# A change to a kernel

A Trainium2 kernel in raw Bass. Each change is traced through the code before it is run; then its result is given, and at the end why.

## The inputs

From the reference program:

~~~python
D_MODEL = 1024
BATCH = 1
SEQ = 512
DEPTH = 2
DEC_BATCH = 1
DEC_SEQ = 64
PAST_LEN = 512
CHUNK = 64
NORM_EPS = 1e-6
GLA_HEADS = 4
GLA_DV = D_MODEL // 2 // GLA_HEADS
GLA_DK = GLA_DV // 2
GLA_K = GLA_HEADS * GLA_DK
GLA_V = GLA_HEADS * GLA_DV
GLA_LR = 16
GLA_GATE_NORMALIZER = 16.0
RWKV_N = 64
RWKV_C = D_MODEL // 2
RWKV_HEADS = RWKV_C // RWKV_N
RWKV_W_LR = 64
RWKV_A_LR = 64
RWKV_G_LR = 128
RWKV_GN_EPS = 64e-5
GLA_COLS = 2 * GLA_K + 2 * GLA_V + GLA_LR
RWKV_COLS = 3 * RWKV_C + RWKV_W_LR + RWKV_A_LR + RWKV_G_LR
IN_COLS = GLA_COLS + RWKV_COLS
MIX_WIDTH = GLA_V + RWKV_C
D_FF = 2816
CONV_W = 3
kernel_name = 'hymba_gla_rwkv7_convffn_stream_step'
_drawn_inputs = setup_inputs
def setup_inputs(seed: int = 0) -> dict:
    key = jax.random.key(seed)
    ks = jax.random.split(key, 30)
    f32 = jnp.float32
    def nrm(k, shape, s):
        return jax.random.normal(k, shape, f32) * s
    return {
        'x_prompt': nrm(ks[0], (BATCH, SEQ, D_MODEL), 1.0),
        'x_sample': nrm(ks[1], (DEC_BATCH, DEC_SEQ, D_MODEL), 1.0),
        'state_gla': nrm(ks[2], (DEPTH, DEC_BATCH, GLA_HEADS, GLA_DK, GLA_DV), 0.1),
        'state_rwkv': nrm(ks[3], (DEPTH, DEC_BATCH, RWKV_HEADS, RWKV_N, RWKV_N), 0.1),
        'state_rwkv_shift': nrm(ks[4], (DEPTH, DEC_BATCH, RWKV_COLS), 1.0),
        'cache_ffn_conv': nrm(ks[5], (DEPTH, DEC_BATCH, CONV_W - 1, D_FF), 1.0),
        'norm_mix': 1.0 + nrm(ks[6], (DEPTH, D_MODEL), 0.02),
        'w_in': nrm(ks[7], (DEPTH, D_MODEL, IN_COLS), D_MODEL ** -0.5),
        'gla_gate_w2': nrm(ks[8], (DEPTH, GLA_LR, GLA_K), GLA_LR ** -0.5),
        'gla_gate_b': nrm(ks[9], (DEPTH, GLA_K), 0.1),
        'gla_norm_w': 1.0 + nrm(ks[10], (DEPTH, GLA_DV), 0.02),
        'rwkv_mu': jax.random.uniform(ks[11], (DEPTH, RWKV_COLS), f32),
        'rwkv_w0': nrm(ks[12], (DEPTH, RWKV_C), 0.5),
        'rwkv_w2': nrm(ks[13], (DEPTH, RWKV_W_LR, RWKV_C), 0.1),
        'rwkv_a0': nrm(ks[14], (DEPTH, RWKV_C), 0.1),
        'rwkv_a2': nrm(ks[15], (DEPTH, RWKV_A_LR, RWKV_C), 0.1),
        'rwkv_g2': nrm(ks[16], (DEPTH, RWKV_G_LR, RWKV_C), RWKV_G_LR ** -0.5),
        'rwkv_k_k': 0.85 + nrm(ks[17], (DEPTH, RWKV_C), 0.05),
        'rwkv_k_a': 1.0 + nrm(ks[18], (DEPTH, RWKV_C), 0.05),
        'rwkv_r_k': nrm(ks[19], (DEPTH, RWKV_HEADS, RWKV_N), 0.1),
        'rwkv_ln_w': 1.0 + nrm(ks[20], (DEPTH, RWKV_C), 0.02),
        'rwkv_ln_b': nrm(ks[21], (DEPTH, RWKV_C), 0.01),
        'w_out': nrm(ks[22], (DEPTH, MIX_WIDTH, D_MODEL), MIX_WIDTH ** -0.5),
        'norm_ffn': 1.0 + nrm(ks[23], (DEPTH, D_MODEL), 0.02),
        'ffn_w_up': nrm(ks[24], (DEPTH, D_MODEL, 2 * D_FF), D_MODEL ** -0.5),
        'ffn_conv_w': nrm(ks[25], (DEPTH, CONV_W, D_FF), CONV_W ** -0.5),
        'ffn_conv_b': nrm(ks[26], (DEPTH, D_FF), 0.01),
        'ffn_w_down': nrm(ks[27], (DEPTH, D_FF, D_MODEL), D_FF ** -0.5),
        'norm_final': 1.0 + nrm(ks[28], (D_MODEL,), 0.02),
    }
def setup_inputs(seed=0):
    import zlib
    import numpy as np
    out = dict(_drawn_inputs(seed))
    spreads = {}
    factors = {'gla_norm_w': 4.079,
     'rwkv_k_k': 14.052,
     'rwkv_ln_w': 5.299,
     'rwkv_ln_b': 21.455,
     'ffn_conv_b': 6.909,
     'norm_final': 7.498}
    for name, (base, spread) in spreads.items():
        noise = np.random.default_rng([zlib.crc32(name.encode()), seed]).standard_normal(out[name].shape)
        drawn = base * np.exp(spread * noise) if base else spread * noise
        out[name] = __import__('jax').numpy.asarray(drawn.astype(out[name].dtype))
    for name, factor in factors.items():
        out[name] = (out[name] * factor).astype(out[name].dtype)
    return out
~~~

## The kernel

This version passes the check below. Parts that the changes do not touch are left out, as marked.

~~~python
from contextlib import ExitStack
import concourse.bass as bass
from concourse import mybir
F32 = mybir.dt.float32
F32R = mybir.dt.float32r
BF16 = mybir.dt.bfloat16
ALU = mybir.AluOpType
ACT = mybir.ActivationFunctionType
P = 128
D = 1024
SEQ = 512
DEC = 64
DEPTH = 2
TOK = SEQ + DEC
C = 64
# ... lines 16 to 21 left out
RC, RN = 512, 64
NP = RC // P
# ... lines 24 to 31 left out
PARTS = (2, 4, 4, 4, 4, 4)
# ... lines 33 to 43 left out
ROWS_A, ROWS_B = {}, {}
# ... lines 45 to 50 left out
NA = _n
# ... lines 52 to 86 left out
def slots(g):
    return slice(g % 2 * max(PARTS), g % 2 * max(PARTS) + PARTS[g])
PE_D = ["P1", "P6", "P2", "P7", "P3"]
AC_D = ["A11", "S2", "S3", "S4", "S1"]
AC_C = ["b", "v", "c"]
SUMS = ["S1", "S2", "S3", "S4"]
DV_L = ["S2", "S3", "S4", "S1"]
DV_U = ["c11", "c22", "g22", "u12"]
SLOT = dict(A12=0, A22=1)
T1, T2, T3, T4 = range(4)
# ... lines 97 to 103 stand in the diff
AC_B = ["Zc", "Yc", "Z1", "U"]
DV_B = ["Z", "W", "Sa", "St"]
DV_A = ["Y"]
PE_G = ["scores", "out", "state"]
AC_G = ["tok", "oE", "oO"]
DV_G = ["scm", "Sa", "Sg"]
PE_Y = ["ymean", "yvar"]
# ... lines 111 to 124 left out
def program(nc, x_prompt, x_sample, state_gla, state_rwkv, state_rwkv_shift, cache_ffn_conv,
# ... lines 126 to 129 left out
    with ExitStack() as ctx:
# ... lines 131 to 156 left out
        w2a2 = sb("w2a2", [P, RC])
# ... lines 158 to 172 left out
        T = [Tall[:, i, :] for i in range(4)]
# ... lines 174 to 197 left out
        tok = [t[:, :, 0:6 * C].rearrange("p x (a h t) -> p x a h t", a=3, h=2) for t in tokens_of]
        gv = [t[:, :, 6 * C:8 * C] for t in tokens_of]
        DET = [cut([P, 2, 2, 3, C]) for _ in range(2)]
        Tf = [cut([P, NP, C]) for _ in range(2)]
        Z, Z1, W, U = (cut([P, NP, C]) for _ in range(4))
        Sraw = W
        Zc, Yc = (cut([P, NP, C]) for _ in range(2))
        St = cut([P, NP, C])
# ... lines 206 to 211 stand in the diff
        stat = work[:, 4864:4864 + NP * 2 * C]
        squares = stat.rearrange("p (a t) -> p a t", t=2 * C)
        xg = work[:, 0:KT * TOK].rearrange("p (k t) -> p k t", t=TOK)
        nsq = [T[i][:, 0:TOK] for i in range(2)]
        nacc = T[2][:, 0:TOK]
        with ExitStack() as s2:
            hh = sb("hh", [P, 2 * max(PARTS), TOK], F32R, s2)
# ... lines 219 to 242 left out
        with ExitStack() as s2:
            xin = sb("xin", [P, 5, D], scope=s2)
        yout = xin
        RW = sb("RW", [P, RT + 2 * NP, TOK])
        R, KK, KA = RW[:, 0:RT], RW[:, RT:RT + NP], RW[:, RT + NP:RT + 2 * NP]
        cum = sb("cum", [P, NP, NCH * CP])
        with_ident = sb("G", [P, C + GT * TOK])
        ident2 = with_ident[:, 0:C]
# ... lines 251 to 255 left out
        PS = [ctx.enter_context(nc.psum_tensor(f"ps{i}", [P, 1024], F32)) for i in range(4)]
        def bank(b):
            return PS[b // 2][:, 512 * (b % 2):512 * (b % 2) + 512]
        gr = [bank(0), bank(1)]
        tk = [bank(2), bank(3)]
# ... lines 261 to 266 left out
        A = dict(A11=half_raw[0][:, 0], A12=half_raw[0][:, 1], A21=half_raw[1][:, 0], A22=half_raw[1][:, 1])
# ... lines 268 to 294 left out
        def pair3(ap, n=C):
            return ap.rearrange("p (a b) -> p a b", b=n)
        def pcol(name, j=0, n=1):
            at, _ = ROWS_A[name] if name in ROWS_A else (NA + ROWS_B[name][0], 0)
            return par[:, at + j:at + j + n]
        def gain(c, k):
            at = c // 2 + (c % 2) * DEPTH if c < 2 * DEPTH else 2 * DEPTH
# ... lines 302 to 334 left out
        pe_f, ac_f, dv_f, po_f = sem("pe_f"), sem("ac_f"), sem("dv_f"), sem("po_f")
# ... lines 336 to 370 left out
        def _(sp):
            def load(s, k, dst, src):
                sp.wait_ge(w_lo[s], k)
                sp.dma_start(dst, src).then_inc(w_loaded[s], 16)
# ... lines 375 to 377 left out
            def x_block(b):
                t0, w = BLOCKS[b]
                src = x_sample[0] if b == 0 else x_prompt[0, t0 - DEC:t0 - DEC + w, :]
                sp.dma_start(xin[0:w, b, :], src).then_inc(x_loaded[b], 16)
# ... lines 382 to 387 left out
            for l in range(0, DEPTH):
                def rows(name, src):
                    t, o, n = (rows_a, *ROWS_A[name]) if name in ROWS_A else (rows_b, *ROWS_B[name])
                    sp.dma_start(t[o:o + n, :], src).then_inc(rows_loaded, 16)
                for it in range(0, RT // 2):
# ... lines 393 to 395 left out
                    if it == 0:
# ... lines 397 to 412 left out
                        sp.dma_start(w2a2[0:64, :], rwkv_w2[l]).then_inc(small_loaded, 16)
                        sp.dma_start(w2a2[64:128, :], rwkv_a2[l]).then_inc(small_loaded, 16)
# ... lines 415 to 479 left out
            for n in range(len(Y_ACT)):
                for done, (b, half) in ((y_act, Y_ACT[n]), (y_dve, Y_DVE[n])):
                    t0, w = BLOCKS[b]
                    cc = slice(half * HALF, (half + 1) * HALF)
                    dst = y_sample[0, :, cc] if b == 0 else y_prompt[0, t0 - DEC:t0 - DEC + w, cc]
                    sp.wait_ge(done, n + 1)
                    sp.dma_start(dst, yout[0:w, b, cc]).then_inc(y_stored, 16)
# ... lines 487 to 490 left out
        def _(po):
# ... lines 492 to 546 left out
            for l in range(0, DEPTH):
# ... lines 548 to 560 left out
                def stage(j):
# ... lines 562 to 565 left out
                    else:
                        po.wait_ge(pe_f, nth(PE_F, l * NCH + j - 1, "tok"))
# ... lines 568 to 573 left out
                def start_inverse(j):
                    n = l * NCH + j
                    for X, N in ((0, "A"), (1, "B")):
                        po.wait_ge(dv_f, nth(DV_F, n, "E"))
                        e.tensor_tensor(DET[1][:, X, :, 1, :], DET[0][:, X, :, 0, :],
                                        ident2[:, :].unsqueeze(1).broadcast_to([P, 2, C]), ALU.add).then_inc(po_f, 1)
# ... lines 580 to 587 left out
                def finish_y(g):
# ... lines 589 to 591 left out
                    e.tensor_tensor(R[:, 0:4, cc], R[:, 0:4, cc], BV[:, :, cc], ALU.add).then_inc(po_y, 1)
# ... lines 593 to 628 left out
        def _(pe):
# ... lines 630 to 654 left out
            def dense(s, k, hi, lo, kts, ready=None, first=0, step=1, spare=False):
                pe.wait_ge(w_lo[s], k + 1)
                pe.wait_ge(psum_free[s], k)
                for kt in range(kts):
                    if ready is not None:
                        pe.wait_ge(ready, first + step * (kt + 1))
# ... lines 661 to 699 left out
            for l in range(0, DEPTH):
# ... lines 701 to 780 left out
                def turn_state(src, out):
                    for p in range(NP):
                        for hp in range(2):
                            h = slice(64 * hp, 64 * hp + 64)
                            mm = e.matmul(out[h, p * C:(p + 1) * C], src[h, p, :], ident2[h, :], start=True, stop=True)
                    mm.then_inc(st_pe, 1)
                HEADS = (slice(0, C), slice(C, 2 * C))
                def all_four(X):
                    for hp in range(2):
                        for q in range(2):
                            yield hp, q, 2 * X + q, HEADS[hp], HEADS[q]
                def front(sem_, order, j, name):
                    pe.wait_ge(sem_, nth(order, l * NCH + j, name))
                back = glas = front
                def gram(j):
                    cc = bass.ds(j * C, C)
                    if j > 0:
                        front(dv_f, DV_F, j - 1, "L5B")
                    if j > 0 and j != 2:
                        back(ac_b, AC_B, j - 1, "Zc")
                    for X in range(2):
                        for b in range(2):
                            at = (2 * X + b) * P
                            for hp, q, p, own, tok_half in all_four(X):
                                src = R[own, 4 + p, cc] if b else KA[own, p, cc]
                                e.matmul(gr[hp][tok_half, at:at + P], src, RW[own, p:p + RT + 1:RT, cc], start=True, stop=True)
                        for hp, q, p, own, tok_half in all_four(X):
                            mm = e.matmul(tk[hp][tok_half, 384 + X * C:384 + (X + 1) * C], KK[own, p, cc], KA[own, p, cc],
                                          start=True, stop=True)
                    mm.then_inc(pe_f, 1)
                def tokens(j):
                    front(po_s, PO_S, j, "gv")
                    front(dv_f, DV_F, j, "D")
                    for a in range(3):
                        for X in range(2):
                            mm = e.transpose(tk[X][:, a * P:(a + 1) * P],
                                             staged[:, a, 2 * X:2 * X + 2, :].rearrange("p q t -> p (q t)"), ident[:, :])
                    for q in range(2):
# ... lines 819 to 846 stand in the diff
                        for X in range(2):
                            n = 2 * hp + X
                            yield n, hp, X, out[:, n * C:(n + 1) * C]
                def carried(i):
                    cc = bass.ds(i * C, C)
                    front(ac_f, AC_F, i, "L4B")
                    if i == 0:
# ... lines 854 to 856 left out
                    for X in range(2):
                        for hp, q, p, own, tok_half in all_four(X):
                            mm = e.matmul(gr[hp][tok_half, X * C:(X + 1) * C], KK[own, p, cc], St[own, p, :],
                                          start=True, stop=True)
                    mm.then_inc(pe_b, 1)
                def carried_y(i):
# ... lines 863 to 866 left out
                    for p in range(NP):
                        for h in HEADS:
                            mm = e.matmul(gb[h, p * C:(p + 1) * C], St[h, p, :], R[h, p, cc], start=True, stop=True)
                    mm.then_inc(pe_b, 1)
                def solve_z(i):
                    front(ac_f, AC_F, i, "tok")
                    front(dv_f, DV_F, i, "MB")
# ... lines 874 to 876 left out
                    for n, hp, X, o in solved(zb):
                        for h in HEADS:
                            mm = e.matmul(o[h], EK[i % 2][h, hp, X, 1, C:2 * C], tok[i % 2][h, X, 2, hp, :],
                                          start=True, stop=True)
                    mm.then_inc(pe_b, 2 if i == 1 else 1)
                def solve_z1(i):
                    back(dv_b, DV_B, i, "Z")
                    front(dv_f, DV_F, i, "L5B")
                    for n, hp, X, o in solved(zb[:, 256:512]):
                        for h in HEADS:
                            mm = e.matmul(o[h], Tf[i % 2][h, n, :], Z[h, n, :], start=True, stop=True)
                    mm.then_inc(pe_b, 2 if i == 1 else 1)
                def solve_z2(i):
                    back(ac_b, AC_B, i, "Z1")
                    for n, hp, X, o in solved(zb):
                        for h in HEADS:
                            mm = e.matmul(o[h], EK[i % 2][h, hp, X, 0, C:2 * C], Z1[h, n, :], start=True, stop=True)
                    mm.then_inc(pe_b, 1)
                def solve_u(i):
                    back(dv_b, DV_B, i, "W")
                    for n, hp, X, o in solved(zb[:, 256:512]):
                        for h in HEADS:
                            mm = e.matmul(o[h], Tf[i % 2][h, n, :], W[h, n, :], start=True, stop=True)
                    mm.then_inc(pe_b, 1)
                def outputs(i):
                    back(ac_b, AC_B, i, "U")
                    for X in range(2):
                        for hp, q, p, own, tok_half in all_four(X):
                            e.matmul(out_banks[own, q, X * C:(X + 1) * C], tok[i % 2][tok_half, X, 2, hp, :],
# ... lines 906 to 909 left out
                    for X in range(2):
                        at = (2 + X) * C
                        for hp, q, p, own, tok_half in all_four(X):
                            e.matmul(out_banks[own, q, at:at + C], tok[i % 2][tok_half, X, 1, hp, :],
# ... lines 914 to 1001 left out
                def chunk_mean(i, out, src):
                    return e.matmul(pair3(out), mean64[:, :], src, start=True, stop=True).then_inc(pe_e, 1)
# ... lines 1004 to 1113 left out
                def product(f, name, out, fresh):
# ... lines 1115 to 1214 left out
        def _(ac):
# ... lines 1216 to 1222 left out
            def split(s, k, width=KT * P):
                ac.wait_ge(w_loaded[s], 16 * k + 16)
                e.activation(whi[s][:, 0:width], raw[s][:, 0:width], ACT.Copy).then_inc(w_hi[s], 1)
# ... lines 1226 to 1229 left out
            def scaled_hi(c, k):
                e.activation(xh[:, k, :], x[:, k, :], ACT.Copy, scale=gain(c, k)).then_inc(n_hi, 1)
# ... lines 1232 to 1235 left out
            def spare_split(k):
                ac.wait_ge(w_loaded[0], 16 * k + 16)
                e.activation(spare_hi[:, :], raw[0][:, 0:KT * P], ACT.Copy).then_inc(w_hi[0], 1)
            def mix_hi(l, it):
                ac.wait_ge(xm_done, (l * FH + it + 1) * 4)
                e.activation(Xhi[:, :, it], xmix[:, :, :], ACT.Copy).then_inc(xm_hi, 1)
            def added(l, pair, c, width, after, rows=False, ready=False, mix=False):
                for k in range(KT):
# ... lines 1244 to 1249 left out
                    if c is not None:
# ... lines 1251 to 1253 left out
                        else:
                            square(c, k)
                            e.activation(xg[:, k, :], x[:, k, :], ACT.Copy, scale=gain(c, k)).then_inc(n_t, 1)
# ... lines 1257 to 1262 left out
                    if mix and s == 1:
                        ac.wait_ge(xm_done, (l * FH + it) * 4)
                        for i in range(2):
                            e.activation(xpair[:, i], x[:, k - 1 + i, :], ACT.Copy, scale=gain(c, k - 1 + i)).then_inc(xp_done, 1)
                    if rows and k == 2:
                        ac.wait_ge(rows_turned, l + 1)
                        ac.wait_ge(stored, l * 64)
                        e.activation(rowout[0:2 * RT, 0, :], PS[3][0:2 * RT, 0:P], ACT.Copy).then_inc(rows_copied, 1)
# ... lines 1271 to 1277 left out
            def sum_squares(b):
# ... lines 1279 to 1282 left out
                e.activation(flat[0:w, 0:D], xin[0:w, b, :], ACT.Square, accum_out=tsum[0:w, b:b + 1]).then_inc(t_sum, 1)
# ... lines 1284 to 1304 left out
            e.activation(trs[:, :], tsum[:, :], ACT.Ln, scale=1.0 / D, bias=scal[:, 0:1]).then_inc(t_rs, 1)
# ... lines 1306 to 1308 left out
            e.activation(nrs[:, :], PS[2][:, 0:TOK], ACT.Copy).then_inc(n_rs, 2)
            for l in range(0, DEPTH):
# ... lines 1311 to 1318 left out
                def decays(p):
                    if p == 0:
                        dve("cum3")
                    e.activation(pair3(T[p][:, 0:TOK]), cells(cum[:, p, :]), ACT.Exp, scale=KAPPA).then_inc(pre_act, 1)
                    mine(f"pi{p}")
                    e.activation(cum[:, p, :], cum[:, p, :], ACT.Exp, scale=-KAPPA).then_inc(pre_act, 1)
                def round_rows(p, ready, name, free):
# ... lines 1326 to 1331 left out
                    for b, part in enumerate("hi"):
                        e.activation(rest_hi[b], G[:, 8 + p, b * HT:(b + 1) * HT], ACT.Copy).then_inc(pre_act, 1)
# ... lines 1334 to 1337 left out
                for t in range(0, RT):
# ... lines 1339 to 1346 left out
                    e.activation(T[2 + s][:, 0:TOK], T[s][:, 1:1 + TOK], ACT.Copy, scale=one_mu[:, j:j + 1]).then_inc(r_own, 1)
                    e.activation(last_rows[:, :, j:j + 1], T[s][:, 64:TOK + 1:SEQ].unsqueeze(2), ACT.Copy).then_inc(r_own, 1)
# ... lines 1349 to 1381 left out
                def copy_gate(p):
                    dve(f"pl{p}")
                    pe_(f"g{p}")
                    e.activation(gate[:, p, :], PS[3][:, 0:TOK], ACT.Copy).then_inc(pre_act, 1)
                def bonus_bias(p):
                    dve(f"bv{p}")
                    e.activation(T[p][:, 0:TOK], T[p][:, 0:TOK], ACT.Identity, bias=pcol("ln_b", p)).then_inc(pre_act, 1)
                for t in range(0, GT):
# ... lines 1390 to 1405 left out
                    if t in (4, 5):
                        q = t - 4
                        dve(f"sc{q}")
                        e.activation(pair3(Ei[:, q, :]), cells(cg[:, q, :]), ACT.Exp, scale=-1.0 / 16).then_inc(pre_act, 1)
# ... lines 1410 to 1420 left out
                        bonus_bias(2)
                bonus_bias(3)
                copy_gate(3)
                def step(sem_, order, j, name):
                    ac.wait_ge(sem_, nth(order, l * NCH + j, name))
                def copy_tokens(j):
                    step(pe_f, PE_F, j, "tok")
# ... lines 1428 to 1438 stand in the diff
                        e.activation(Zc.rearrange("p (h x) t -> p h (x t)", h=2),
                                     PS[0].rearrange("p (h n) -> p h n", h=2)[:, :, 0:2 * C], ACT.Copy).then_inc(ac_b, 1)
                def copy_carried_y(i):
                    if i != 1:
                        step(pe_b, PE_B, i, "Yc")
                        e.activation(Yc[:, :, :], pair3(gb[:, 0:4 * C]), ACT.Copy).then_inc(ac_b, 1)
                def copy_back(i, name, dst, src):
                    step(pe_b, PE_B, i, name)
                    e.activation(dst, pair3(src), ACT.Copy).then_inc(ac_b, 3 if i == 1 and name == "Z1" else 1)
                def group(g):
                    c0, w = GROUPS[g][0] * C, GROUPS[g][1] * C
                    return l * len(GROUPS) + g, slice(c0, c0 + w), w
# ... lines 1451 to 1474 left out
                def round_stat(name):
# ... lines 1476 to 1483 left out
                    elif kind == "o":
# ... lines 1485 to 1487 left out
                    for b in range(2):
                        src = R[:, 2 * b:2 * b + 2, cc] if kind == "m" else \
                            pair3(SQ[:, int(kind == "o"), b * 2 * w:(b + 1) * 2 * w], w)
                        e.activation(pair3(rest_hi[b][:, 0:2 * w], w), src, ACT.Copy).then_inc(ac_r, 1)
# ... lines 1492 to 1507 left out
                def mixed_o(g):
# ... lines 1509 to 1513 left out
                    e.activation(mh[:, 0:4, cc], G[:, 4:8, cc], ACT.Copy).then_inc(mo_hi, 1)
                def mixed_y(g):
# ... lines 1516 to 1520 left out
                    e.activation(mh[:, 4:8, cc], R[:, 0:4, cc], ACT.Copy).then_inc(my_hi, 1)
                def square_chunk(name, src, dst):
                    ac.wait_ge(dv_e, nth(DV_E, l, "c" + name))
                    e.activation(dst, src, ACT.Square).then_inc(ac_e, 1)
                def log_chunk(name, src, dst):
                    ac.wait_ge(pe_e, nth(PE_E, l, "v" + name))
                    e.activation(dst, pair3(src), ACT.Ln, bias=scal[:, 2:3]).then_inc(ac_e, 1)
                e.preload_act_table_set(LN_EXP)
                for i in range(-1, LAST):
# ... lines 1530 to 1566 left out
                    e.activation(gk, gb[:, 4 * C:6 * C], ACT.Copy).then_inc(ac_g, 1)
# ... lines 1568 to 1606 left out
                def quad_hi(f, name):
# ... lines 1608 to 1622 left out
                    if name[0] == "A":
                        slot = 1 if name == "A22" else 0
                        ac.wait_ge(w_loaded[slot], 16 * turn(slot, l, PAIRS["ffn"] + f) + 16)
                        src = A[name]
                    else:
                        ac.wait_ge(d_sum, nth(SUMS, folded(l, f), name))
                        src = by_tile(sums[:, SUMS.index(name)])
# ... lines 1630 to 1634 left out
                def down_hi(g, it, s):
# ... lines 1636 to 1641 left out
                    e.activation(down_parts(whi_all, g, s), down_raw(g, s), ACT.Copy).then_inc(e_hi[s], 1)
# ... lines 1643 to 1656 left out
                def inner_hi(f):
                    t = l * FF + f
                    slot = f if f < PARTS[0] else (f + 2) % (2 * max(PARTS))
                    ac.wait_ge(f_dve, t * len(F_DV) + F_DV.index("h1") + 1)
                    e.activation(hh[:, slot, :], hf[:, :], ACT.Copy).then_inc(f_hi, 1)
                def copy_b(f):
                    ac.wait_ge(d_prod, nth(PE_D, folded(l, f), "P1"))
                    ac.wait_ge(psum_free[1], turn(1, l, PAIRS["ffn"] + f))
                    e.activation(bank_b, bank_a, ACT.Copy).then_inc(d_copy, 1)
                def move_v(f):
                    ac.wait_ge(tile_done[0], turn(0, l, PAIRS["ffn"] + f) + 1)
                    ac.wait_ge(psum_free[0], turn(0, l, PAIRS["ffn"] + f))
                    e.activation(vs[:, :], bank_v, ACT.Copy).then_inc(d_copy, 1)
                def copy_c(f):
                    ac.wait_ge(d_prod, nth(PE_D, folded(l, f), "P6"))
                    ac.wait_ge(psum_free[0], turn(0, l, PAIRS["ffn"] + f))
                    e.activation(bank_c, bank_b, ACT.Copy).then_inc(d_copy, 1)
# ... lines 1674 to 1741 left out
        def _(dv):
# ... lines 1743 to 1757 left out
            def add_square(c, k, s):
                dv.wait_ge(n_sq, (c - 1) * KT + k + 1)
                dv.wait_ge(n_acc, (c - 1) * (KT + 1) + k + 1)
                e.scalar_tensor_tensor(out=nacc, in0=nacc, scalar=1.0, in1=nsq[s], op0=ALU.mult, op1=ALU.add).then_inc(n_acc, 1)
# ... lines 1762 to 1771 left out
            for l in range(0, DEPTH):
# ... lines 1773 to 1775 left out
                e.tensor_scalar(one_ka[:, :], pcol("k_a", 0, NP), -1.0, 1.0, ALU.mult, ALU.add).then_inc(par_ready, 1)
                e.tensor_scalar(r_k64[:, :], pcol("r_k", 0, NP), 64.0, None, ALU.mult).then_inc(par_ready, 1)
                e.tensor_scalar(one_mu[:, :], pcol("mu", 0, RT), -1.0, 1.0, ALU.mult, ALU.add).then_inc(par_ready, 1)
# ... lines 1779 to 1787 left out
                at = l * KT
                dv.wait_ge(wlr_loaded, 16 * (l + 1))
                e.tensor_tensor(wlr[:, :, 0:LR], wlr[:, :, 0:LR],
                                gains[:, at:at + KT].unsqueeze(2).broadcast_to([P, KT, LR]), ALU.mult).then_inc(wlr_scaled, 1)
# ... lines 1792 to 1796 left out
                def scaled(t):
# ... lines 1798 to 1806 left out
                    e.tensor_copy(T[s][:, 0:1], par[:, shift + ORDER[t]:shift + ORDER[t] + 1]).then_inc(r_scaled, 1)
                def shifted(t):
                    s, j, n = t % 2, ORDER[t], l * RT + t
                    dv.wait_ge(r_own, 2 * n + 2)
                    e.memset(T[s][:, 64:65], 0.0).then_inc(r_pad, 1)
                    dv.wait_ge(r_pad, n + 1)
                    e.scalar_tensor_tensor(out=R[:, j, :], in0=T[s][:, 0:TOK], scalar=par[:, mu + j:mu + j + 1],
                                           in1=T[2 + s][:, 0:TOK], op0=ALU.mult, op1=ALU.add).then_inc(r_out, 1)
# ... lines 1815 to 1872 left out
                def logits(q):
                    z, az = G[:, 4 + 2 * q, :], G[:, 5 + 2 * q, :]
                    pe_(f"l{q}")
                    e.tensor_scalar(z, PS[2 + q][:, 0:TOK], pcol("gate_b", q), None, ALU.add).then_inc(pre_dve, 1)
# ... lines 1877 to 1983 left out
                def step(sem_, order, j, name):
                    dv.wait_ge(sem_, nth(order, l * NCH + j, name))
                def mask_inverse(j):
                    step(pe_f, PE_F, j, "gram")
                    e.tensor_tensor(DET[0][:, :, :, 2, :],
                                    PS[1].rearrange("p (h n) -> p h n", h=2)[:, :, 6 * C:8 * C]
                                    .rearrange("p h (x t) -> p h x t", x=2),
                                    m_bd[:, :].unsqueeze(1).unsqueeze(1).broadcast_to([P, 2, 2, C]), ALU.mult).then_inc(dv_f, 1)
                    det = DET[0].rearrange("p h x c t -> p (h x) c t")
                    e.tensor_tensor(det[:, :, 0, :], PS[0].rearrange("p (a b t) -> p a b t", a=4, b=2)[:, :, 0, C:2 * C],
                                    m_be[:, :].unsqueeze(1).broadcast_to([P, NP, C]), ALU.mult).then_inc(dv_f, 1)
                def mask_gram(j, hp):
# ... lines 1996 to 2011 stand in the diff
                        e.tensor_copy(Z[:, :, :], pair3(zb[:, 0:256])).then_inc(dv_b, 1)
                    else:
                        step(ac_b, AC_B, i, "Zc")
                        e.tensor_tensor(Z[:, :, :], Zc[:, :, :], pair3(zb[:, 0:256]), ALU.add).then_inc(dv_b, 1)
                def add_y(i):
                    y = by_pair(R[:, 0:4, bass.ds(i * C, C)])
                    step(pe_b, PE_B, i, "S")
                    if i == 1:
                        e.tensor_copy(y, from_rows(0)).then_inc(dv_a, 1)
                    else:
                        step(ac_b, AC_B, i, "Yc")
                        e.tensor_tensor(y, by_pair(Yc), from_rows(0), ALU.add).then_inc(dv_a, 1)
                def add_rest(i):
                    step(pe_b, PE_B, i, "Z2")
                    step(dv_b, DV_B, i, "Z")
                    e.tensor_tensor(W[:, :, :], Z[:, :, :], pair3(zb[:, 0:256]), ALU.add).then_inc(dv_b, 1)
                def new_state(i):
                    decay = Plast[:, :, i:i + 1].broadcast_to([P, NP, C])
                    step(pe_b, PE_B, i, "S")
                    if i == 1:
                        e.tensor_tensor(by_pair(St), from_rows(2 * C), by_pair(decay), ALU.mult).then_inc(dv_b, 2)
                    else:
                        if i == 0:
                            dv.wait_ge(st_dve, l + 1)
                        else:
                            step(dv_b, DV_B, i - 1, "St")
                        e.tensor_tensor(by_pair(St), by_pair(St), from_rows(2 * C), ALU.add).then_inc(dv_b, 1)
                def decayed_state(i):
                    if i != 1:
                        decay = Plast[:, :, i:i + 1].broadcast_to([P, NP, C])
                        step(dv_b, DV_B, i, "Sa")
                        e.tensor_tensor(St[:, :, :], St[:, :, :], decay, ALU.mult).then_inc(dv_b, 1)
                def mask_scores(j):
                    step(pe_g, PE_G, j, "scores")
                    e.tensor_tensor(scm[:, :, :], pair3(gb[:, 384:512]),
                                    m_gram[:, 0, 0:C].unsqueeze(1).broadcast_to([P, 2, C]), ALU.mult).then_inc(dv_g, 1)
                def new_gla_state(j):
                    step(pe_g, PE_G, j, "state")
                    decay = EgL[:, :, j:j + 1].broadcast_to([P, 2, GDV])
                    if j == 1:
                        e.tensor_tensor(Sg[:, :, :], pair3(gb[:, 0:256], GDV), decay, ALU.mult).then_inc(dv_g, 2)
                    else:
                        if j > 0:
                            step(dv_g, DV_G, j - 1, "Sg")
                        e.tensor_tensor(Sg[:, :, :], Sg[:, :, :], pair3(gb[:, 0:256], GDV), ALU.add).then_inc(dv_g, 1)
                        step(dv_g, DV_G, j, "Sa")
                        e.tensor_tensor(Sg[:, :, :], Sg[:, :, :], decay, ALU.mult).then_inc(dv_g, 1)
                def group(g):
                    c0, w = GROUPS[g][0] * C, GROUPS[g][1] * C
                    return l * len(GROUPS) + g, slice(c0, c0 + w), w
# ... lines 2062 to 2064 left out
                def centre(g):
                    m, cc, w = group_y(g)
                    dv.wait_ge(pe_y, nth(PE_Y, m, "ymean"))
                    e.scalar_tensor_tensor(out=R[:, 0:4, cc], in0=pair3(pb[:, 0:NP * w], w), scalar=-1.0,
                                           in1=R[:, 0:4, cc], op0=ALU.mult, op1=ALU.add).then_inc(dv_c, 1)
                def stat_rest(name):
# ... lines 2071 to 2073 left out
                    for b in range(2):
                        src = R[:, 2 * b:2 * b + 2, cc] if kind == "m" else \
                            pair3(SQ[:, int(kind == "o"), b * 2 * w:(b + 1) * 2 * w], w)
                        e.tensor_tensor(pair3(rest_lo[b][:, 0:2 * w], w), src, pair3(rest_hi[b][:, 0:2 * w], w).bitcast(F32),
                                        ALU.subtract).then_inc(dv_r, 1)
                def scale_o(g):
                    m, cc, w = group(g)
                    dv.wait_ge(ac_o, nth(AC_O, m, "oex"))
                    e.scalar_tensor_tensor(out=G[:, 4:8, cc], in0=G[:, 4:8, cc], scalar=pcol("gla_w"),
                                           in1=pair3(SQ[:, 1, 0:NP * w], w), op0=ALU.mult, op1=ALU.mult).then_inc(dv_o, 1)
# ... lines 2084 to 2098 left out
                def keep_states(c, src):
                    dv.wait_ge(st_pe, l * 3 + c)
                    e.tensor_copy(StT, pair3(src[:, 0:NP * C])).then_inc(kept, 1)
                def mine(name):
                    dv.wait_ge(dv_e, nth(DV_E, l, name))
                def chunk_centre(name, src, cc):
                    dv.wait_ge(pe_e, nth(PE_E, l, "m" + name))
                    e.scalar_tensor_tensor(out=R[:, 0:4, cc], in0=pair3(src), scalar=-1.0,
                                           in1=R[:, 0:4, cc], op0=ALU.mult, op1=ALU.add).then_inc(dv_e, 1)
                for i in range(-1, LAST):
                    j = i + 1
                    po_, py = O_AT.get(i), Y_AT.get(i)
                    if i == 0:
                        step(dv_g, DV_G, 0, "Sg")
                        e.tensor_copy(SgO, Sg[:, :, :]).then_inc(kept, 1)
                    if i == 1:
                        keep_states(2, pb)
                    if i >= 0:
                        add_z(i)
                    mask_inverse(j)
                    mask_gram(j, 0)
                    mask_gram(j, 1)
                    if po_ is not None and i < LAST - 1:
# ... lines 2122 to 2127 stand in the diff
                    if i == LAST - 1:
                        scale_o(i // 2)
                        scale_y(i // 2 - 1)
                    if i >= 2 and i % 2 == 0:
                        mixed_o(i // 2 - 1)
# ... lines 2133 to 2140 stand in the diff
                            new_state(i)
                            if py is None or i == LAST - 1:
                                decayed_state(i)
                            add_y(i)
                        if k == 3 and i == LAST - 1:
                            stat_rest(f"v{py}")
                        if k == 3 and py is not None and i < LAST - 1:
                            decayed_state(i)
                        if k == 3 and i % 2 == 1 and 1 <= i < LAST - 1:
                            scale_o(i // 2)
                    if i == -1:
# ... lines 2152 to 2159 stand in the diff
                        stat_rest(f"m{Y_AT[i + 1]}")
                seventh, eighth = slice((LAST - 1) * C, LAST * C), slice(LAST * C, TOK)
                add_z(LAST)
                chunk_centre("7", bank(5)[:, 256:512], seventh)
                mixed_o(N_Y - 1)
                mixed_y(N_Y - 2)
                add_rest(LAST)
# ... lines 2167 to 2185 left out
                e.tensor_tensor(R[:, 0:4, c3], R[:, 0:4, c3], BV[:, :, c3], ALU.add).then_inc(dv_e, 1)
# ... lines 2187 to 2192 left out
                e.tensor_tensor(R[:, 0:4, cc], R[:, 0:4, cc], BV[:, :, cc], ALU.add).then_inc(dv_e, 1)
# ... lines 2194 to 2196 left out
                step(dv_g, DV_G, LAST, "Sg")
# ... lines 2198 to 2215 left out
                def add_tiles(pair, c=None, mix=False):
                    if c is not None:
                        clear_squares()
                    for it in range(0, KT // 2):
                        for s in range(2):
                            xt = x[:, 2 * it + s, :]
                            dv.wait_ge(tile_done[s], turn(s, l, pair + it) + 1)
                            e.tensor_tensor(by_half(xt), by_half(xt), acc(PS[s]), ALU.add).then_inc(psum_free[s], 1)
# ... lines 2224 to 2237 left out
                def quad_sum(f, name):
# ... lines 2239 to 2255 left out
                    e.tensor_tensor(out, *terms, ALU.add).then_inc(d_sum, 1)
# ... lines 2257 to 2266 left out
                def keep_last(f):
                    for r in range(2):
                        e.tensor_copy(last_conv[:, r:4:2, f:f + 1], up[:, 64 + r:580:SEQ + 2].unsqueeze(2)).then_inc(f_dve, 1)
                def conv_rest(f):
                    t = l * FF + f
                    dv.wait_ge(f_cv, t + 1)
                    e.scalar_tensor_tensor(out=cv[:, :], in0=up[:, 1:3 + TOK], scalar=par[:, cw + FF + f:cw + FF + f + 1],
                                           in1=cv[:, :], op0=ALU.mult, op1=ALU.add).then_inc(f_dve, 1)
                    dv.wait_ge(f_dve, t * len(F_DV) + F_DV.index("c1") + 1)
                    e.scalar_tensor_tensor(out=cv[:, :], in0=up[:, 2:4 + TOK],
                                           scalar=par[:, cw + 2 * FF + f:cw + 2 * FF + f + 1],
                                           in1=cv[:, :], op0=ALU.mult, op1=ALU.add).then_inc(f_dve, 1)
# ... lines 2279 to 2285 left out
                def inner_lo(f):
                    slot = f if f < PARTS[0] else (f + 2) % (2 * max(PARTS))
# ... lines 2288 to 2325 left out
                def folded_up(f):
# ... lines 2327 to 2344 left out
                    e.tensor_tensor(hf[:, HT:TOK], bank_b, vs[:, :], ALU.add).then_inc(u_add, 1)
# ... lines 2346 to 2350 left out
                    e.tensor_tensor(up[:, 4 + HT:4 + TOK], bank_c, vs[:, :], ALU.add).then_inc(psum_free[0], 1)
# ... lines 2352 to 2366 left out
                def add_down(g, it, s):
                    xt = x[:, 2 * it + s, :]
                    dv.wait_ge(e_done[s], down(l, g, it) + 1)
                    e.tensor_tensor(by_half(xt), by_half(xt), acc(PS[2 + s]), ALU.add).then_inc(e_free[s], 1)
# ... lines 2371 to 2415 left out
~~~

## The check

Each version is built for the chip and then run in the instruction-level simulator with its race detector on. The run must end, and the outputs must be finite and agree with the reference within bounds. A version can fail by a data race, a semaphore race, a deadlock, NaN or inf, wrong values, a read of memory that it has not written, or a refusal by the build. The simulator fills memory that was never written with NaN and refuses most reads of bytes that still belong to an earlier tile.

## Change 1, to the kernel above

~~~diff
--- before.py
+++ after.py
@@ -97,7 +97,7 @@
 PRODUCTS = dict(P1="A11", P5="S1", P6="S2", P2="A12", P7="S3", P3="S4", P4="A22")
 PE_F = ["gram", "tok", "L1A", "L1B", "L2A", "L2B", "L3A", "L3B", "L4A", "L4B", "L5A", "L5B"]
 AC_F = ["tok", "L1A", "L1B", "L2A", "L2B", "L3A", "L3B", "L4A", "L4B"]
-DV_F = ["D", "E", "MA", "MB", "L2A", "L2B", "L3A", "L3B", "L4A", "L4B", "L5A", "L5B"]
+DV_F = ["D", "E", "MA", "MB", "L1A", "L1B", "L2A", "L2B", "L3A", "L3B", "L4A", "L4B", "L5A", "L5B"]
 PO_F = ["TA", "TB"]
 PO_S = ["bv", "kv", "gv"]
 PE_B = ["Zc", "Z", "Yc", "Z1", "Z2", "U", "S"]
@@ -206,6 +206,7 @@
         Sg = cut([P, 2, GDV])
         gk = w2a2[:, 0:2 * C]
         scm = w2a2[:, 2 * C:4 * C].rearrange("p (q t) -> p q t", q=2)
+        factor = w2a2[:, 4 * C:8 * C].rearrange("p (h x t) -> p h x t", h=2, x=2)
         SQ = cut([P, 2, NP * 2 * C])
         spare_hi = xh.rearrange("p k t -> p (k t)")[:, 3584:3584 + KT * P]
         spare_lo = xh.rearrange("p k t -> p (k t)")[:, 2560:2560 + KT * P]
@@ -819,28 +820,38 @@
                         mm = e.transpose(tk[q][:, 6 * C:8 * C], staged_v[:, q, :], ident[:, :])
                     mm.then_inc(pe_f, 1)
                 def level(j, hp, k):
-                    N, d = "AB"[hp], DET[(k + 1) % 2]
-                    powers = gr[hp][:, 0:4 * C].rearrange("p (x c t) -> p x c t", x=2, c=2)
-                    product = pair3(tk[hp][:, 0:2 * C])
+                    N, d, banks = "AB"[hp], DET[(k + 1) % 2], (gr, tk)[hp]
                     if k == 1:
+                        powers = gr[hp][:, 0:4 * C].rearrange("p (x c t) -> p x c t", x=2, c=2)
                         front(dv_f, DV_F, j, "M" + N)
-                    else:
+                        for X in range(2):
+                            for h in HEADS:
+                                e.matmul(powers[h, X, 0], d[h, hp, X, 2], d[h, hp, X, 0], start=True, stop=True)
+                            for h in HEADS:
+                                mm = e.matmul(powers[h, X, 1], d[h, hp, X, 0], d[h, hp, X, 2], start=True, stop=True)
+                        mm.then_inc(pe_f, 1)
+                        return
+                    if k == 2:
+                        front(ac_f, AC_F, j, "L1B")
+                    elif k < 5:
                         front(ac_f, AC_F, j, f"L{k - 1}{N}")
-                        if k == 2:
-                            front(po_f, PO_F, j, "T" + N)
-                            front(ac_f, AC_F, j, "tok")
-                        else:
-                            front(dv_f, DV_F, j, f"L{k - 1}{N}")
-                    for X in range(2):
-                        for h in HEADS:
-                            if k < 4:
-                                mm = e.matmul(powers[h, X, 0], d[h, hp, X, 2], d[h, hp, X, 0], start=True, stop=True)
-                        for h in HEADS:
-                            if k < 5:
-                                mm = e.matmul(powers[h, X, 1], d[h, hp, X, 0], d[h, hp, X, 2], start=True, stop=True)
-                        for h in HEADS:
-                            if k > 1:
-                                mm = e.matmul(product[h, X], d[h, hp, X, 2], d[h, hp, X, 1], start=True, stop=True)
+                    else:
+                        front(ac_f, AC_F, j, "L4B")
+                    if k < 4:
+                        for i, h in enumerate(HEADS):
+                            for X in range(2):
+                                e.matmul(banks[i][HEADS[X], 0:C], d[h, hp, X, 2], d[h, hp, X, 0], start=True, stop=True)
+                    if k < 5:
+                        for i, h in enumerate(HEADS):
+                            for X in range(2):
+                                e.matmul(banks[i][HEADS[X], 2 * C:3 * C], d[h, hp, X, 0], d[h, hp, X, 2], start=True, stop=True)
+                    if k == 2:
+                        front(po_f, PO_F, j, "T" + N)
+                    front(dv_f, DV_F, j, f"L{k - 1}{N}")
+                    for i, h in enumerate(HEADS):
+                        for X in range(2):
+                            out = banks[i][HEADS[X], C:2 * C] if k < 5 else tk[i][HEADS[X], hp * C:(hp + 1) * C]
+                            mm = e.matmul(out, factor[h, hp, X], d[h, hp, X, 1], start=True, stop=True)
                     mm.then_inc(pe_f, 1)
                 def solved(out):
                     for hp in range(2):
@@ -1428,11 +1439,13 @@
                     e.activation(tokens_of[j % 2], PS[1].rearrange("p (x n) -> p x n", x=2), ACT.Copy).then_inc(ac_f, 1)
                 def copy_powers(j, hp, k):
                     step(pe_f, PE_F, j, f"L{k}" + "AB"[hp])
-                    src = gr[hp][:, 0:4 * C].rearrange("p (x c t) -> p x c t", x=2, c=2)
-                    if k < 4:
-                        e.activation(DET[k % 2][:, hp, :, 0:3:2, :], src, ACT.Copy).then_inc(ac_f, 1)
-                    else:
-                        e.activation(DET[k % 2][:, hp, :, 2, :], src[:, :, 1, :], ACT.Copy).then_inc(ac_f, 1)
+                    if k == 1:
+                        src = gr[hp][:, 0:4 * C].rearrange("p (x c t) -> p x c t", x=2, c=2)
+                        e.activation(DET[1][:, hp, :, 0:3:2, :], src, ACT.Copy).then_inc(ac_f, 1)
+                    else:
+                        kept_slots = slice(0, 3) if k < 4 else slice(1, 3)
+                        src = PS[hp].rearrange("p (x c t) -> p x c t", x=2, c=8)[:, :, kept_slots, :]
+                        e.activation(DET[k % 2][:, hp, :, kept_slots, :], src, ACT.Copy).then_inc(ac_f, 1)
                 def copy_carried(i):
                     if i != 1:
                         step(pe_b, PE_B, i, "Zc")
@@ -1996,16 +2009,14 @@
                     e.tensor_tensor(EK[j % 2][:, hp].rearrange("p x b t -> p x (b t)"), gr[hp].rearrange("p (x n) -> p x n", x=2),
                                     m_gram[:, :, :].rearrange("p b t -> p (b t)").unsqueeze(1).broadcast_to([P, 2, 2 * P]),
                                     ALU.mult).then_inc(dv_f, 1)
-                def add_power(j, X, k):
-                    N = "AB"[X]
-                    step(pe_f, PE_F, j, f"L{k}{N}")
-                    if k == 2:
-                        step(po_f, PO_F, j, "T" + N)
-                    else:
-                        step(dv_f, DV_F, j, f"L{k - 1}{N}")
-                    src = pair3(tk[X][:, 0:2 * C])
-                    dst = DET[k % 2][:, X, :, 1, :] if k < 5 else Tf[j % 2][:, 2 * X:2 * X + 2, :]
-                    e.tensor_tensor(dst, DET[(k + 1) % 2][:, X, :, 1, :], src, ALU.add).then_inc(dv_f, 1)
+                def next_factor(j, X, k):
+                    step(ac_f, AC_F, j, f"L{k}" + "AB"[X])
+                    e.tensor_tensor(factor[:, X], DET[k % 2][:, X, :, 2, :], ident2[:, :].unsqueeze(1).broadcast_to([P, 2, C]),
+                                    ALU.add).then_inc(dv_f, 1)
+                def keep_inverse(j):
+                    step(pe_f, PE_F, j, "L5B")
+                    e.tensor_copy(Tf[j % 2].rearrange("p (h x) t -> p x h t", h=2),
+                                  PS[1].rearrange("p (x c t) -> p x c t", x=2, c=8)[:, :, 0:2, :]).then_inc(dv_f, 2)
                 def add_z(i):
                     step(pe_b, PE_B, i, "Z")
                     if i == 1:
@@ -2122,6 +2133,8 @@
                         stat_rest(f"o{po_}")
                     if i >= 0:
                         add_rest(i)
+                    next_factor(j, 0, 1)
+                    next_factor(j, 1, 1)
                     mask_scores(j)
                     if py is not None:
                         centre(py)
@@ -2133,8 +2146,8 @@
                         if i >= 4:
                             mixed_y(i // 2 - 2)
                     for k in (2, 3, 4):
-                        add_power(j, 0, k)
-                        add_power(j, 1, k)
+                        next_factor(j, 0, k)
+                        next_factor(j, 1, k)
                         if k == 2 and i >= 0:
                             if py is not None and i < LAST - 1:
                                 stat_rest(f"v{py}")
@@ -2152,8 +2165,7 @@
                         dv.wait_ge(st_pe, l * 3 + 1)
                         e.tensor_copy(St[:, :, :], pair3(pb[:, 0:NP * C])).then_inc(st_dve, 1)
                     new_gla_state(j)
-                    add_power(j, 0, 5)
-                    add_power(j, 1, 5)
+                    keep_inverse(j)
                     if i % 2 == 1 and 3 <= i < LAST - 1:
                         scale_y(i // 2 - 1)
                     if i + 1 in Y_AT and i + 1 < LAST - 1:
~~~

### Trace

1. The hunks in order:
 - `DV_F` gains `L1A`, `L1B`, going from 12 to 14 entries.
 - `factor` names columns 256:512 of `w2a2`, beside `gk` (0:128) and `scm` (128:256).
 - `level` keeps k=1 in `gr[hp]`. For k=2..4, hp 0 writes banks 0 and 1 and hp 1 writes banks 2 and 3; k=5 writes banks 2 and 3. The product now uses `factor`.
 - `copy_powers` takes three slots for k=2,3 and two for k=4, including slot 1.
 - `add_power` becomes `next_factor` (k=1..4) and `keep_inverse` (`dv_f` +2).
 - The DVE loop places two `next_factor(...,1)` calls after `add_rest(i)` and replaces the later adds.

2. Algebra. Formerly T' = T + D.T T, where D is slot 2. Now `factor = D + ident2`, and `e.matmul(out, factor[h, hp, X], d[h, hp, X, 1])` gives (D+I).T T, the same value. `start=True, stop=True` on every matmul leaves no accumulation group open. The seed for k=2 is `DET[1]` slot 1, written by GpSimd as slot 0 plus identity, in the same place as before.

3. Does the layout survive? The output goes to `banks[i][HEADS[X], ...]`, and the copy views `PS[hp]` as x=bank, c=8. So source block (half i, x X) lands in DET at (half X, x i). k=2 swaps, k=3 restores, k=4 swaps. At k=5 the source (half i, x X) holds original block (half X, x i), and writes `tk[i][HEADS[X], hp*C:...]`. `keep_inverse` puts bank i, column block hp into `Tf` index 2*hp+i on half X. That is original block (half X, x i), and `solved` reads n = 2*hp+X. Four swaps cancel. Powers and factors are swapped alike, because `next_factor` reads the same DET that the matmul reads.

4. Slots in the banks. c slot 0 = 0:64, slot 1 = 64:128, slot 2 = 128:192. For k=2,3 all three are written on both halves of both banks. For k=4, slots 1 and 2 are written and `slice(1, 3)` reads exactly those. At k=5, 0:64 and 64:128 of banks 2 and 3 are written, and `[:, :, 0:2, :]` reads those. Nothing unwritten is read.

5. PSUM reuse at k=2. L2A now writes bank 1 too. ACT last read it in L1B, and `front(ac_f, AC_F, j, "L1B")` waits for that. `mask_gram` on bank 1 is MB, awaited by L1B. L2B writes banks 2 and 3, read by `copy_tokens`; `tok` precedes `L1B` in `AC_F`, so the removed tok wait is implied. DVE's read of 384:512 there is D, awaited by `tokens`.

6. k=3 and 4. L3A waits ac L2A, the only reader of banks 0 and 1; L3B waits ac L2B for banks 2 and 3. `next_factor` reads SBUF only, so ACT is the sole PSUM reader here. Both k=5 parts write banks 2 and 3, and both wait ac `L4B`. Meanwhile `carried` writes banks 0 and 1, also after L4B, while DVE may read banks 2 and 3 in `keep_inverse`: the banks are disjoint. The next `gram` waits for dv_f `L5B` of j-1, which protects banks 2 and 3.

7. Do two row tiles meet in one bank and quadrant? The Trainium skill's PSUM page says TensorE writes from different row tiles may not. Row half i always goes to bank i of the pair; X chooses the output half. At k=1, row half h writes partition half h of a bank, so the quadrants are separate. The operands agree in start partition: `factor[h]` with `d[h]`. No meeting remains within a level.

8. DET hazards. ACT L2 overwrites `DET[0]` slots 0..2, and GpSimd read slot 0. PE L2 waits for `po_f` T before its incrementing product, and ACT waits for PE L2. ACT L3 overwrites `DET[1]`; DVE's factor read for k=1 is behind dv_f L1, which PE awaited in L2. The next GpSimd seed of `DET[1]` waits for E of j, behind gram(j), which follows all levels of j-1. `mask_inverse` writes `DET[0]` after DVE's own k=4 read, and behind gram.

9. `factor` hazards. DVE rewrites `factor[:, X]` for k after ac L{k}, which follows pe L{k}, the last PE read of the former factor. k=1 of the next chunk follows L5B. Columns 256:512 do not overlap `gk` or `scm`. The low-rank matmuls read `w2a2` earlier in PE order, before L1. The layer 1 load follows layer 0's weight stream on SP; its own guard is left out, though it must already protect `gk` and `scm` for the same chunks.

10. Counts. Chunk n: `next_factor` gives L1A at 14n+5 and L4B at 14n+12; `keep_inverse` raises 14n+12 to 14n+14 = L5B. At j=0 this is 12 to 14, at LAST likewise. Its `+2` skips L5A, which no printed wait needs. Only DVE increments `dv_f`, and the names keep program order: MB, L1A, L1B, L2A. The counts agree.

11. Deadlock question. DVE runs `add_rest(i)` (waits pe_b Z2) before `next_factor(j, 0, 1)`, and PE L2A now waits for that. If PE issued L2A before `solve_z2(i)`, there would be a cycle. The PE interleave is left out. What is visible: formerly L3A waited for dv L2A, which followed `add_rest`, `mask_scores` and `centre`, so those were already required before L3A. The new calls stand before `mask_scores` and right after `add_rest`, which asks only that Z2 precede L2A. No printed line breaks that.

12. Other new waits. DVE L2A now waits for ACT L2A, and L5A waits for ac L4B. ACT's L4B needs only pe L4B, before L5A in `PE_F`. The ACT order around L4A and L4B is left out, as is that around L2A and L2B. No printed cycle arises.

13. Legality. DVE `next_factor` has two SBUF inputs starting at partition 0. `keep_inverse` has one PSUM input and fp32 SBUF output. The ACT copy is four-dimensional from PSUM, and ACT may read PSUM. `Tf[j % 2]` was last read by the solves of chunk j-2, ahead of DVE's `new_state(j-2)`. No space is added.

14. Weighing. Values, slots, banks and counts all close. The riskiest new access is L2A writing bank 1 and L2B writing banks 2 and 3; `front(ac_f, AC_F, j, "L1B")` closes both. The remaining doubt is the unprinted PE and ACT order against the earlier dv_f L1 wait, which would show as a deadlock. The forecast is a pass.

Verdict before the run: it passes the check (chance of passing: 77 in 100).

### Result

The version passed the check. It also gave the right result on a Trainium2 chip.

## Why change 1 passed

A near version failed with a data race:

~~~text
PsumBankConflict: PSUM bank conflict (core 0): DVE READ(ps0) and the earlier PE WRITE(ps0) both use PSUM bank 0, partitions 0-31, and nothing orders them: the earlier instruction is PE instruction #1430 and engine DVE is only synchronized with PE instructions through #1427.
Prior Instruction I-2982 :  PE Matmult out=[dt.float32@ps0_set+384:[[1024, 64], [1, 64]]] in=[dt.float32@work_set+4608:[[9216, 64], [1, 64]], dt.float32@work_set+4480:[[9216, 64], [1, 64]]] start_tensor_calc=True stop_tensor_calc=True tile_size=(64, 64) tile_position=(0, 0) 
[cut]
~~~

From that version to this one:

~~~diff
--- before.py
+++ after.py
@@ -821,34 +821,35 @@
                     mm.then_inc(pe_f, 1)
                 def level(j, hp, k):
-                    N, d = "AB"[hp], DET[(k + 1) % 2]
-                    def at(slot):
-                        return slice(hp * 4 * C + slot * C, hp * 4 * C + (slot + 1) * C)
+                    N, d, banks = "AB"[hp], DET[(k + 1) % 2], (gr, tk)[hp]
                     if k == 1:
-                        front(dv_f, DV_F, j, "MB")
+                        powers = gr[hp][:, 0:4 * C].rearrange("p (x c t) -> p x c t", x=2, c=2)
+                        front(dv_f, DV_F, j, "M" + N)
                         for X in range(2):
                             for h in HEADS:
-                                e.matmul(gr[X][h, at(0)], d[h, hp, X, 2], d[h, hp, X, 0], start=True, stop=True)
+                                e.matmul(powers[h, X, 0], d[h, hp, X, 2], d[h, hp, X, 0], start=True, stop=True)
                             for h in HEADS:
-                                mm = e.matmul(gr[X][h, at(2)], d[h, hp, X, 0], d[h, hp, X, 2], start=True, stop=True)
+                                mm = e.matmul(powers[h, X, 1], d[h, hp, X, 0], d[h, hp, X, 2], start=True, stop=True)
                         mm.then_inc(pe_f, 1)
                         return
-                    front(ac_f, AC_F, j, f"L{k - 1}{N}")
-                    if k < 5:
-                        front(dv_f, DV_F, j, f"L{k - 1}{N}")
+                    if k == 2:
+                        front(ac_f, AC_F, j, "L1B")
+                    elif k < 5:
+                        front(ac_f, AC_F, j, f"L{k - 1}{N}")
+                    else:
+                        front(ac_f, AC_F, j, "L4B")
                     if k < 4:
                         for i, h in enumerate(HEADS):
                             for X in range(2):
-                                e.matmul(gr[i][HEADS[X], at(0)], d[h, hp, X, 2], d[h, hp, X, 0], start=True, stop=True)
+                                e.matmul(banks[i][HEADS[X], 0:C], d[h, hp, X, 2], d[h, hp, X, 0], start=True, stop=True)
                     if k < 5:
                         for i, h in enumerate(HEADS):
                             for X in range(2):
-                                e.matmul(gr[i][HEADS[X], at(2)], d[h, hp, X, 0], d[h, hp, X, 2], start=True, stop=True)
+                                e.matmul(banks[i][HEADS[X], 2 * C:3 * C], d[h, hp, X, 0], d[h, hp, X, 2], start=True, stop=True)
                     if k == 2:
                         front(po_f, PO_F, j, "T" + N)
-                    if k == 5:
-                        front(dv_f, DV_F, j, "L4" + N)
+                    front(dv_f, DV_F, j, f"L{k - 1}{N}")
                     for i, h in enumerate(HEADS):
                         for X in range(2):
-                            out = gr[i][HEADS[X], at(1)] if k < 5 else tk[i][HEADS[X], hp * C:(hp + 1) * C]
+                            out = banks[i][HEADS[X], C:2 * C] if k < 5 else tk[i][HEADS[X], hp * C:(hp + 1) * C]
                             mm = e.matmul(out, factor[h, hp, X], d[h, hp, X, 1], start=True, stop=True)
                     mm.then_inc(pe_f, 1)
@@ -1439,12 +1440,11 @@
                 def copy_powers(j, hp, k):
                     step(pe_f, PE_F, j, f"L{k}" + "AB"[hp])
-                    src = PS[0].rearrange("p (x h c t) -> p x h c t", x=2, h=2, c=4)[:, :, hp]
                     if k == 1:
-                        slots_ = slice(0, 3, 2)
-                    elif k < 4:
-                        slots_ = slice(0, 3)
-                    else:
-                        slots_ = slice(1, 3)
-                    e.activation(DET[k % 2][:, hp, :, slots_, :], src[:, :, slots_, :], ACT.Copy).then_inc(ac_f, 1)
+                        src = gr[hp][:, 0:4 * C].rearrange("p (x c t) -> p x c t", x=2, c=2)
+                        e.activation(DET[1][:, hp, :, 0:3:2, :], src, ACT.Copy).then_inc(ac_f, 1)
+                    else:
+                        kept_slots = slice(0, 3) if k < 4 else slice(1, 3)
+                        src = PS[hp].rearrange("p (x c t) -> p x c t", x=2, c=8)[:, :, kept_slots, :]
+                        e.activation(DET[k % 2][:, hp, :, kept_slots, :], src, ACT.Copy).then_inc(ac_f, 1)
                 def copy_carried(i):
                     if i != 1:
@@ -2011,12 +2011,11 @@
                                     ALU.mult).then_inc(dv_f, 1)
                 def next_factor(j, X, k):
-                    step(pe_f, PE_F, j, f"L{k}" + "AB"[X])
-                    if k < 5:
-                        src = PS[0].rearrange("p (x h c t) -> p x h c t", x=2, h=2, c=4)[:, :, X, 2, :]
-                        e.tensor_tensor(factor[:, X], src, ident2[:, :].unsqueeze(1).broadcast_to([P, 2, C]), ALU.add)\
-                         .then_inc(dv_f, 1)
-                    else:
-                        e.tensor_copy(Tf[j % 2][:, 2 * X:2 * X + 2, :],
-                                      PS[1].rearrange("p (x n) -> p x n", x=2)[:, :, X * C:(X + 1) * C]).then_inc(dv_f, 1)
+                    step(ac_f, AC_F, j, f"L{k}" + "AB"[X])
+                    e.tensor_tensor(factor[:, X], DET[k % 2][:, X, :, 2, :], ident2[:, :].unsqueeze(1).broadcast_to([P, 2, C]),
+                                    ALU.add).then_inc(dv_f, 1)
+                def keep_inverse(j):
+                    step(pe_f, PE_F, j, "L5B")
+                    e.tensor_copy(Tf[j % 2].rearrange("p (h x) t -> p x h t", h=2),
+                                  PS[1].rearrange("p (x c t) -> p x c t", x=2, c=8)[:, :, 0:2, :]).then_inc(dv_f, 2)
                 def add_z(i):
                     step(pe_b, PE_B, i, "Z")
@@ -2167,6 +2166,5 @@
                         e.tensor_copy(St[:, :, :], pair3(pb[:, 0:NP * C])).then_inc(st_dve, 1)
                     new_gla_state(j)
-                    next_factor(j, 0, 5)
-                    next_factor(j, 1, 5)
+                    keep_inverse(j)
                     if i % 2 == 1 and 3 <= i < LAST - 1:
                         scale_y(i // 2 - 1)
~~~

The easiest place to break is a reader emptying one half's PSUM result while TensorE already computes the other half. In the near version both halves shared banks 0 and 1. `next_factor` waited only for that half's `L{k}` and read `PS[0]`, while `level` went on to the B half and wrote `gr[...]` at column offset `hp * 4 * C`.

The message's output `ps0_set+384` fits `at(2)` for `hp` 1, since 256 + 128 = 384. Likely this is L1B's third matmul after L1A's end: 1427 + 3 = 1430, at tile position (0, 0). Different columns give no protection. The message itself counts by bank, and the Trainium skill's PSUM page says to guard by bank and quadrant.

Here `banks = (gr, tk)[hp]` puts A in banks 0 and 1 and B in banks 2 and 3 for k=2 to 4. At k=1, A has bank 0 and B bank 1, and `front(ac_f, AC_F, j, "L1B")` holds L2A until both are copied. `next_factor` waits on `ac_f` and reads `DET` in SBUF. At k=5 the halves share banks 2 and 3 again, so `keep_inverse` reads once, after `L5B`.

The trace in hindsight. The forecast was right. Steps 5 and 6 decided it: bank reuse behind `L1B`, ACT as the only PSUM reader for k=2 to 4, and disjoint banks beside `carried`. Recounting gives L1A at 14n+5, L4B at 14n+12 and L5B at 14n+14, and four half/index swaps that cancel.

Step 9 assumed an unprinted guard for layer 1's `w2a2` load. Steps 11 and 12 rested on left-out PE and ACT order. The pass settles those doubts for the check. The correct result on the chip is separate evidence that the values come out right there. The trace never stated that `keep_inverse` waits for `L5B` on `pe_f`, nor why a single read after `L5B` is needed; the counts in step 10 are those of `dv_f` and do not order that read.

To carry over. When a change lets one engine read a PSUM result while TensorE continues with a sibling result, list the bank and quadrant of each. Disjoint columns of one bank and quadrant need waits that order the read with every TensorE write there, or else separate banks or quadrants.
